# A change to a kernel

A Trainium2 kernel in raw Bass. Each change is traced through the code before it is run; then its result is given, and at the end why.

## The inputs

From the reference program:

~~~python
D_MODEL = 2048
BATCH = 1
SEQ = 512
DEPTH = 1
DEC_BATCH = 8
DEC_SEQ = 8
PAST_LEN = 4096
PAGE_SIZE = 128
D_MIX = D_MODEL
HEAD_DIM = 128
A_WIDTH = D_MIX // 2
A_HEADS = A_WIDTH // HEAD_DIM
B_WIDTH = D_MIX - A_WIDTH
B_GROUPS = B_WIDTH // HEAD_DIM
CHUNK = 128
CONV_W = 3
D_FF = ((8 * D_MODEL) // 3 + 255) // 256 * 256
IN_COLS = 2 * A_WIDTH + 3 * B_WIDTH
EPS = 1e-6
kernel_name = "hybrid_chunk_sgu_shortconv_convffn_step"
_drawn_inputs = setup_inputs
def setup_inputs(seed: int = 0) -> dict:
    key = jax.random.key(seed)
    ks = jax.random.split(key, 24)
    f32 = jnp.float32
    nrm = lambda k, s, sc=1.0: (jax.random.normal(k, s, f32) * sc)
    gain = lambda k, s: 1.0 + 0.1 * jax.random.normal(k, s, f32)
    return {
        "x_prompt": nrm(ks[0], (BATCH, SEQ, D_MODEL)),
        "x_sample": nrm(ks[1], (DEC_BATCH, DEC_SEQ, D_MODEL)),
        "state_conv_mix": nrm(ks[2], (DEPTH, DEC_BATCH, CONV_W - 1, B_WIDTH)),
        "state_conv_ffn": nrm(ks[3], (DEPTH, DEC_BATCH, CONV_W - 1, D_FF)),
        "norm_mix_g": gain(ks[4], (DEPTH, D_MODEL)),
        "w_in": nrm(ks[5], (DEPTH, D_MODEL, IN_COLS), D_MODEL ** -0.5),
        "sgu_norm_g": gain(ks[6], (DEPTH, A_WIDTH)),
        "w_s": nrm(ks[7], (DEPTH, A_HEADS, CHUNK, CHUNK), CHUNK ** -0.5),
        "b_s": gain(ks[8], (DEPTH, A_HEADS, CHUNK)),
        "conv_mix_w": nrm(ks[9], (DEPTH, CONV_W, B_WIDTH), CONV_W ** -0.5),
        "conv_mix_b": nrm(ks[10], (DEPTH, B_WIDTH), 0.01),
        "out_norm_a_g": gain(ks[11], (DEPTH, A_WIDTH)),
        "out_norm_b_g": gain(ks[12], (DEPTH, B_WIDTH)),
        "w_out": nrm(ks[13], (DEPTH, D_MIX, D_MODEL), D_MIX ** -0.5),
        "norm_ffn_g": gain(ks[14], (DEPTH, D_MODEL)),
        "w_gate": nrm(ks[15], (DEPTH, D_MODEL, D_FF), D_MODEL ** -0.5),
        "w_up": nrm(ks[16], (DEPTH, D_MODEL, D_FF), D_MODEL ** -0.5),
        "conv_ffn_w": nrm(ks[17], (DEPTH, CONV_W, D_FF), CONV_W ** -0.5),
        "conv_ffn_b": nrm(ks[18], (DEPTH, D_FF), 0.01),
        "w_down": nrm(ks[19], (DEPTH, D_FF, D_MODEL), D_FF ** -0.5),
        "final_norm_g": gain(ks[20], (D_MODEL,)),
    }
def setup_inputs(seed=0):
    import zlib
    import numpy as np
    out = dict(_drawn_inputs(seed))
    spreads = {}
    factors = {'conv_mix_b': 8.0, 'conv_ffn_b': 8.0}
    for name, (base, spread) in spreads.items():
        noise = np.random.default_rng([zlib.crc32(name.encode()), seed]).standard_normal(out[name].shape)
        drawn = base * np.exp(spread * noise) if base else spread * noise
        out[name] = __import__('jax').numpy.asarray(drawn.astype(out[name].dtype))
    for name, factor in factors.items():
        out[name] = (out[name] * factor).astype(out[name].dtype)
    return out
~~~

## The kernel

This version passes the check below. Parts that the changes do not touch are left out, as marked.

~~~python
from contextlib import ExitStack
import concourse.bass as bass
from concourse import mybir
F32 = mybir.dt.float32
F32R = mybir.dt.float32r
ALU = mybir.AluOpType
ACT = mybir.ActivationFunctionType
ds = bass.ds
P = 128
def build_layer(nc, x_prompt, x_sample, state_conv_mix, state_conv_ffn, norm_mix_g, w_in, sgu_norm_g,
                w_s, b_s, conv_mix_w, conv_mix_b, out_norm_a_g, out_norm_b_g, w_out, norm_ffn_g,
                w_gate, w_up, conv_ffn_w, conv_ffn_b, w_down, final_norm_g,
                y_prompt, y_sample, new_mix_prompt, new_ffn_prompt, new_mix_sample, new_ffn_sample,
                new_chunk_v):
    _, SEQ, DM = x_prompt.shape
    NB, NS, _ = x_sample.shape
    FF = w_gate.shape[2]
    AW = sgu_norm_g.shape[1]
    assert w_s.shape[2] == P and AW % P == 0 and conv_mix_b.shape[1] == AW and DM == 2 * AW
    SAMP = NB * NS
    T = SEQ + SAMP
    HALF = T // 2
    KT = DM // P
    HEADS = AW // P
    TB = SEQ // P
    FT = FF // P
    PK = KT // 2
    PJ = KT // 2
    STD = 4
    PAIRS = FT // 2
    VISITS = KT // 2
    CHUNKS = ((0, 3), (3, 3), (6, 4), (10, 4), (14, 4), (18, 4))
    LAST_V = VISITS * (len(CHUNKS) - 1)
# ... lines 34 to 39 stand in the diff
    N0 = G0 + 4 * STD
    NQ = 7
    N_LAST = N0 + NQ * (FT - STD - 1)
    D0 = N0 + NQ * (FT - STD)
# ... lines 44 to 48 left out
    with ctx:
        def psum(name, shape):
            return ctx.enter_context(nc.psum_tensor(name, shape, F32))
        def sem(name):
            return ctx.enter_context(nc.semaphore(name))
# ... lines 54 to 57 left out
        def sb(name, shape, dt=F32, at=None):
            n = 4
            for s in shape[1:]:
                n *= s
            n = -(-n // 32) * 32
            off = place[0] if at is None else at
            if at is None:
                place[0] += n
                assert place[0] <= base + ARENA, (name, place[0] - base)
            return nc.alloc_sbuf_tensor_at(name, shape, dt, offset=off)
# ... lines 68 to 74 left out
        x_nat = [sb("x_nat0", [P, DM]), sb("x_nat1", [P, DM])]
# ... lines 76 to 95 left out
        assert place[0] <= n_at + 2 * FORM and h_at + 4 * FORM == n_at
        place[0] = n_at + 2 * FORM
        raw_at = place[0]
        raw = sb("raw", [P, 2, PK, P])
        w_hi_at = place[0]
# ... lines 101 to 106 stand in the diff
        vn_at = u_at + 3 * HALF * 4
        vn = sb("vn", [P, T], at=vn_at)
        up_sum = sb("up_sum", [P, T], at=vn_at)
        rms_at = place[0]
        rms = sb("rms", [P, T])
        rb = sb("rb", [P, T])
# ... lines 113 to 123 left out
        ident = sb("ident", [P, P])
# ... lines 125 to 131 left out
        scaled = sb("scaled", [P, T])
# ... lines 133 to 162 left out
        fin_g = [rms, rb]
        fin_sq = [u_gelu, vn]
        G_MIX, G_FFN, G_FIN, G_SGU, G_OUT, MIX_W, MIX_B = 0, 16, 32, 48, 56, 72, 96
        ps = psum("ps", [P, 8, 512])
        def pair(p, half):
            return ps[:, 2 * p + half, 0:HALF]
# ... lines 169 to 171 left out
            return Xr[:, :, :].rearrange("p (j e) (h t) -> p j e h t", e=2, h=2)[:, js, e, half, :]
        T_BANK, SSQ_BANK, MIX_BANK = 4, 5, 6
        t_samp = ps[0:SAMP, 7, 0:128]
# ... lines 175 to 180 stand in the diff
        down_landed = [sem(f"down_landed{i}") for i in range(2)]
        form_landed = [sem(f"form_landed{i}") for i in range(12)]
        s13_ready = sem("s13_ready")
# ... lines 184 to 208 left out
        s2_done = sem("s2_done")
        s4_done = sem("s4_done")
        c11_done = sem("c11_done")
# ... lines 212 to 217 stand in the diff
        vecs_landed = sem("vecs_landed")
        late_landed = sem("late_landed")
        vec_t = sem("vec_t")
        vec_ready = sem("vec_ready")
        x_t = sem("x_t")
        xT_copied = sem("xT_copied")
        xg_ready = sem("xg_ready")
        xhi_ready = sem("xhi_ready")
        xlo_ready = sem("xlo_ready")
# ... lines 227 to 237 left out
        tile_read = sem("tile_read")
# ... lines 239 to 285 left out
        xp, xs = x_prompt[0], x_sample.rearrange("b s d -> (b s) d")
# ... lines 287 to 314 left out
        def act_round(r):
            return ((ue[:, 0:2, :], slice(0, 2)), (ue[:, 0:5:4, :], slice(2, 5, 2)),
                    (ue[:, 1:3, :], slice(3, 7, 3)), (ue[:, 0:1, :], slice(5, 6)))[r]
# ... lines 318 to 325 left out
        block = ctx.enter_context(nc.Block())
        @block.sync
        def _(sp):
# ... lines 329 to 354 stand in the diff
            with sp.Fori(0, HEADS // 2) as i:
                for s in range(2):
                    tile2(w_in, i * 2 + s, i * 4 + (2 * HEADS + 2 * s))
            with sp.Fori(0, HEADS) as i:
                for s, part in enumerate((4, 3, 2)):
                    tile2(w_in, i + part * HEADS, i * 6 + (4 * HEADS + 2 * s))
            with sp.Fori(0, KT) as i:
                tile2(w_out, i, i * 2 + IN_PIECES)
            for half in range(2):
                load(G0 + 2 * half, 0, col(w_gate, 0, half))
                load(G0 + 2 * half + 1, 1, col(w_up, 0, half))
# ... lines 366 to 368 left out
            def quad_loads(i, u, first=False):
                n, f = first_piece(i, u), i * 4 + u
                def part(w, e, dst, landed):
                    sp.dma_start(dst, wpart(w, f, e)).then_inc(landed, 16)
                if first:
                    sp.wait_ge(lo_ready, n - 1)
                    part(w_gate, 0, raw[:, 0], raw_landed[0])
                    sp.wait_ge(b12_read, 1)
                    part(w_up, 0, raw_c[:, :, :], c_landed)
                    part(w_up, 1, raw_d[:, :, :], d_landed)
                    sp.wait_ge(lo_ready, n)
                    part(w_gate, 1, raw[:, 1], raw_landed[1])
                else:
                    sp.wait_ge(sum_done, i * 16 + (u * 4 - 16))
                    part(w_up, 0, raw_c[:, :, :], c_landed)
                    sp.wait_ge(lo_ready, n - 2)
                    part(w_gate, 1, raw[:, 1], raw_landed[1])
                    sp.wait_ge(lo_ready, n - 1)
                    part(w_up, 1, raw_d[:, :, :], d_landed)
                    sp.wait_ge(lo_ready, n)
# ... lines 389 to 394 left out
            for v in range(VISITS * len(CHUNKS)):
                f0, n, g = visit(v)
                if v == 0:
                    sp.wait_ge(stage_b_out, 16 * (PAIRS - 2))
                    sp.wait_ge(sum_done, 4 * (FT - STD) - 1)
                elif v == 1:
                    sp.wait_ge(form_landed[1], 16)
                sp.wait_ge(lo_ready, N_LAST + 4 if v == 0 else D0 if v == 1 else D0 + NQ * (v - 1))
# ... lines 403 to 405 left out
            for n in range(2):
                sp.wait_ge(out_a, n + 1)
                cols = slice(n * AW, (n + 1) * AW)
                sp.dma_start(y_prompt[0][P:2 * P, cols], out_nat[:, 1, cols]).then_inc(stored_sp, 16)
            sp.wait_ge(out_a, 3)
            sp.dma_start(y_prompt[0][3 * P:4 * P, :], out_nat[:, 3, :]).then_inc(stored_sp, 16)
            sp.wait_ge(rows_out, 5 * 16)
            sp.wait_ge(v_out[0], 16 * HEADS // 2)
            sp.wait_ge(v_out[1], 16 * HEADS // 2)
            sp.wait_ge(stored_sp, 3 * 16)
            sp.wait_ge(stored, 4 * 16)
        @block.gpsimd
        def _(pool):
            g = nc.gpsimd
            g.memset(ident[:, :], 0.0).then_inc(consts_ready, 1)
# ... lines 421 to 574 left out
            def sums13(v):
                pool.wait_ge(down_landed[v % 2], 16 * (v // 2 + 1))
                if v == 1:
                    pool.wait_ge(piece_done, D0)
                    pool.wait_ge(s13_ready, 2)
                    pool.wait_ge(lo_ready, D0 + 3)
                g.tensor_tensor(down_sum(v), down_form(v, 6), down_form(v, 5), ALU.add).then_inc(s13_ready, 1)
                g.tensor_tensor(down_form(v, 6), down_form(v, 0), down_form(v, 6), ALU.subtract).then_inc(s13_ready, 1)
# ... lines 583 to 645 left out
            for n in range(2):
                pool.wait_ge(out_d, n + 1)
                cols = slice(n * AW, (n + 1) * AW)
                g.dma_start(y_prompt[0][0:P, cols], out_nat[:, 0, cols]).then_inc(stored, 16)
            pool.wait_ge(out_d, 3)
            g.dma_start(y_sample.rearrange("b s d -> (b s) d"), out_nat[0:SAMP, TB, :]).then_inc(stored, 16)
            pool.wait_ge(out_d, 4)
            g.dma_start(y_prompt[0][2 * P:3 * P, :], out_nat[:, 2, :]).then_inc(stored, 16)
# ... lines 654 to 664 stand in the diff
                if k == 0:
                    act.wait_ge(down_landed[v % 2], 16 * (v // 2 + 1))
                elif k == 1:
                    act.wait_ge(s13_ready, 2 * v + 1)
                elif k in (3, 4):
                    act.wait_ge(s24_ready, 2 * v + k - 2)
                elif k == 6:
# ... lines 672 to 678 stand in the diff
                    act.wait_ge(*prev)
                a.activation(rms[:, 0:SEQ], ps[:, SSQ_BANK, :], ACT.Sqrt, bias=eps_t, scale=scale)
                a.activation(rms[:, SEQ:T], ssq_samp, ACT.Sqrt, bias=eps_t, scale=scale).then_inc(rms_ready, 1)
            act.wait_ge(vec_t, 1)
            a.activation(vecs[:, 0:KT], ps[:, 1, 0:KT], ACT.Copy).then_inc(vec_ready, 1)
            def x_hi(u):
                tb, kq = u // 4, u % 4
                n = P if tb < TB else SAMP
                act.wait_ge(xg_ready, u + 1)
                a.activation(h_hi[:, 4 * kq:4 * kq + 4, tb * P:tb * P + n], xg_of(kq, n),
                             ACT.Copy).then_inc(xhi_ready, 1)
            def x_square(tb):
                n = P if tb < TB else SAMP
                act.wait_ge(x_t, 4 * tb + 4)
                a.activation(x_nat[tb][0:n, :], x_nat[tb][0:n, :], ACT.Square,
                             accum_out=ssq_nat[0:n, tb:tb + 1]).then_inc(ssqn_ready, 1)
            act.wait_ge(consts_ready, 3)
            for tb in range(TB + 1):
                n = P if tb < TB else SAMP
                for kq in range(4):
                    u = 4 * tb + kq
                    x_hi(u)
                    a.activation(X[:, 4 * kq:4 * kq + 4, tb * P:tb * P + n],
                                 ps[:, 4 + kq, 0:4 * n].rearrange("p (k t) -> p k t", k=4),
# ... lines 703 to 720 stand in the diff
            act.wait_ge(ssq_done, 1)
            act.wait_ge(xlo_ready, 4 * (TB + 1))
            a.activation(rb[:, 0:SEQ], ps[:, SSQ_BANK, :], ACT.Copy)
            a.activation(rb[:, SEQ:T], ssq_samp, ACT.Copy).then_inc(rms_ready, 1)
            def gelu_v(i, t):
                act.wait_ge(tile_read, t + 1)
                a.activation(X[:, ds(i, 1), :].rearrange("p a t -> p (a t)"), scaled[:, :],
                             ACT.Gelu_apprx_tanh).then_inc(gelu_done, 1)
            def split2_hi(q, c, done):
                for s in range(2):
                    split_hi(q + s, c + s, (piece_done, done + s))
# ... lines 732 to 740 left out
            for n in range(2):
                a.activation(wsT[:, 4 * n:4 * n + 4, :].rearrange("p h i -> p (h i)"), ps[:, 4 + n, :],
                             ACT.Copy).then_inc(param_ready, 1)
            a.activation(ffnv[:, 0:11, :].rearrange("p r t -> p (r t)"), ps[:, 6, 0:11 * FT],
                         ACT.Copy).then_inc(param_ready, 1)
            a.activation(ffnv[:, 11:, :].rearrange("p r t -> p (r t)"), ps[:, 7, 0:9 * FT],
                         ACT.Copy).then_inc(param_ready, 1)
# ... lines 748 to 752 left out
            def gelu_u(i):
                act.wait_ge(tile_read, i + (HEADS + 1))
                a.activation(u_gelu[:, :], scaled[:, :], ACT.Gelu_apprx_tanh).then_inc(gelu_done, 1)
            def v_store(i, s):
                act.wait_ge(v_t, i + 1)
                a.activation(v_nat[:, s, 0:TB, :].rearrange("p b d -> p (b d)"), ps[:, T_BANK, :], ACT.Copy)
                a.activation(v_nat[0:SAMP, s, TB, :], t_samp, ACT.Copy).then_inc(v_ready, 1)
# ... lines 760 to 784 left out
            def group_b(i, c, first=False, last=False):
# ... lines 786 to 791 left out
                if last:
                    for k in range(2):
                        act.wait_ge(y_ready, k + 1)
                        a.activation(y01[:, k, 0, :], X[:, k, :], ACT.Copy).then_inc(yhi_ready, 1)
# ... lines 796 to 805 left out
            def y_hi(k):
                act.wait_ge(y_ready, k + 1)
                a.activation(h_hi[:, ds(k, 1), :].rearrange("p a t -> p (a t)"),
                             X[:, ds(k, 1), :].rearrange("p a t -> p (a t)"), ACT.Copy).then_inc(yhi_ready, 1)
# ... lines 810 to 821 left out
            def x2_square(half):
# ... lines 823 to 825 left out
                else:
                    act.wait_ge(tile_read, IN_TILES + KT)
                a.activation(sq[:, hs], X[:, KT - 1, hs], ACT.Square).then_inc(xsq_ready, 1)
            def x2_root(half):
                act.wait_ge(ssq_done, 3 + KT + half)
                act.wait_ge(y_ready, KT)
                a.activation(rms[:, half * HALF:(half + 1) * HALF], ps[:, (SSQ_BANK, MIX_BANK)[half], 0:HALF], ACT.Sqrt,
                             bias=eps_t, scale=1.0 / DM).then_inc(rms_ready, 1)
            def quad_hi(half, j):
                act.wait_ge(xn_ready, half * KT + 2 * j + 2)
                a.activation(hq[:, 2 * half:2 * half + 2, 0, j, :], X[:, 2 * j:2 * j + 2, half * HALF:(half + 1) * HALF],
                             ACT.Copy).then_inc(hqhi_ready, 1)
# ... lines 838 to 854 left out
            def act_hi(j, r, first=False):
# ... lines 856 to 862 left out
                if own:
                    if not first:
                        act.wait_ge(stage_b_out, j * 16 - 16)
                elif isinstance(j, int) and j == 0:
                    if not first:
                        act.wait_ge(act_stored, 16 * r)
                else:
                    last = isinstance(j, int) and j == PAIRS - 1
# ... lines 871 to 877 stand in the diff
                return i * 16 + (u * 4 + k - 16)
            def form_hi(i, u, t):
                n = first_piece(i, u) + t
                c = (N0 + NQ * u + t) % 4
                act.wait_ge(piece_done, n - 3)
                if t < 2:
                    act.wait_ge(raw_landed[1 - t], a_landed(i, u))
                elif t == 5:
# ... lines 886 to 888 left out
                a.activation(w_hi[:, c], quad_form(t), ACT.Copy).then_inc(hi_ready, 1)
            def t_form_hi(dst, x, subs):
                for h in range(2):
                    js = slice(4 * h, 4 * h + 4)
                    act.wait_ge(t_sub, subs - 1 + h)
                    a.activation(dst(js), x(js), ACT.Copy).then_inc(t_hi, 1)
            def std_quad(q):
# ... lines 896 to 909 left out
                a.activation(zs[:, :, 2:], samp8(ps[:, b + 1, SEQ - HALF:HALF]), ACT.Copy).then_inc(z_ready, 1)
# ... lines 911 to 937 left out
            def quad(i, u, prev=True, last=False):
# ... lines 939 to 948 left out
                a.activation(snap[:, :], ps[:, b, 0:HALF], ACT.Copy).then_inc(s1_done, 1)
# ... lines 950 to 956 left out
                a.activation(up_sum[:, HALF:T], ps[:, b + 1, 0:HALF], ACT.Copy).then_inc(s5_done, 1)
# ... lines 958 to 993 left out
            def bank_snap(v, n, k, bank, done):
# ... lines 995 to 999 left out
                a.activation(snaps[:, n, :], ps[:, bank, 0:HALF], ACT.Copy).then_inc(done, 1)
            def fill_c(v):
# ... lines 1002 to 1007 left out
                a.activation(ps[:, banks(v)[2], 0:HALF], X[:, 2 * gv, 0:HALF], ACT.Copy).then_inc(c_filled, 1)
            def fill_d(v):
                gv = v % VISITS
                act.wait_ge(bank_read, 3 * (v - 1) + 3 if v > LAST_V else 3 * (v - 2) + 3)
                a.activation(ps[:, banks(v)[3], 0:HALF], X[:, 2 * gv + 1, 0:HALF], ACT.Copy, scale=-1.0).then_inc(d_filled, 1)
# ... lines 1013 to 1016 left out
            def last_tile(j, read):
# ... lines 1018 to 1026 left out
                a.activation(fin_g[j % 2][:, :], X[:, j, :], ACT.Copy, scale=vecs[:, G_FIN + j:G_FIN + j + 1]).then_inc(fg_ready, 1)
# ... lines 1028 to 1060 left out
            a.activation(rms_nat[0:SAMP, TB:TB + 1], ps[0:SAMP, 0, TB:TB + 1], ACT.Sqrt, bias=eps_t[0:SAMP],
                         scale=1.0 / DM).then_inc(frms_ready, 1)
            act.wait_ge(frrms_ready, 1)
            act.wait_ge(f_ready, KT)
            for tb, cols in ((1, slice(0, AW)), (1, slice(AW, DM)), (3, slice(0, DM))):
                a.activation(out_nat[:, tb, cols], out_nat[:, tb, cols], ACT.Copy,
                             scale=rms_nat[:, tb:tb + 1]).then_inc(out_a, 1)
        @block.vector
        def _(dve):
# ... lines 1070 to 1072 left out
            def split_lo(q, c):
                dve.wait_ge(hi_ready, q + 1)
                v.tensor_tensor(w_lo[:, c % 4], raw[:, c % 2], w_hi[:, c % 4].bitcast(F32),
                                ALU.subtract).then_inc(lo_ready, 1)
# ... lines 1077 to 1085 stand in the diff
            dve.wait_ge(consts_ready, 2)
            v.tensor_copy(ones_r[:, :], mix_rows[:, :, :].rearrange("p r t -> p (r t)")[:, 0:P]).then_inc(ones_ready, 1)
            def x_lo(u):
                tb, kq = u // 4, u % 4
                n = P if tb < TB else SAMP
                at = (slice(None), slice(4 * kq, 4 * kq + 4), slice(tb * P, tb * P + n))
                dve.wait_ge(xhi_ready, u + 1)
                v.tensor_tensor(h_lo[at], xg_of(kq, n), h_hi[at].bitcast(F32), ALU.subtract).then_inc(xlo_ready, 1)
            dve.wait_ge(vec_ready, 1)
            for tb in range(TB + 1):
                n = P if tb < TB else SAMP
                for kq in range(4):
                    u = 4 * tb + kq
                    dve.wait_ge(x_t, u + 1)
                    if tb >= 1:
                        dve.wait_ge(xlo_ready, u - 3)
# ... lines 1102 to 1113 stand in the diff
                n = P if tb < TB else SAMP
                v.tensor_tensor_reduce(x_nat[tb][0:n, :], x_nat[tb][0:n, :], x_nat[tb][0:n, :], 1.0, 0.0, ALU.mult, ALU.add,
                                       ssq_nat[0:n, tb:tb + 1]).then_inc(ssqd_ready, 1)
            v.tensor_copy(sel[:, :, :], ident[:, 0:NS].rearrange("p (a j) -> p a j", a=1).broadcast_to([P, NB, NS])
                          ).then_inc(sel_ready, 1)
            dve.wait_ge(nat_ready, 1)
            v.reciprocal(rms_nat, rms_nat).then_inc(rrms_ready, 1)
            dve.wait_ge(rrms_ready, 1)
            for tb in range(TB + 1):
                n = P if tb < TB else SAMP
# ... lines 1124 to 1134 stand in the diff
            with dve.Fori(1, HEADS // 2) as i:
                for s in range(2):
                    v_tile(i * 2 + s, s)
                    split2_lo(i * 4 + (2 * s + 4), 2 * s)
            dve.wait_ge(corner_done, 1)
            v.tensor_tensor(ws_blk[:, :, :, :],
                            ps[0:SAMP, 4, 0:SAMP].rearrange("p (h a i) -> p h a i", h=HEADS, a=1).broadcast_to([SAMP, HEADS, NB, NS]),
                            blk_mask.rearrange("p (a b c) -> p a b c", a=1, c=1).broadcast_to([SAMP, HEADS, NB, NS]),
                            ALU.mult).then_inc(blk_ready, 1)
            def norm_v(i):
                v.scalar_tensor_tensor(out=vn[:, :], in0=row(X, i), scalar=vecs[:, ds(i + G_SGU, 1)],
                                       in1=rv[:, :], op0=ALU.mult, op1=ALU.mult).then_inc(vn_ready, 1)
            def square_y(n):
                dve.wait_ge(y_raw, n + 1)
                dve.wait_ge(ssq_done, n + 2)
                v.tensor_tensor(sq[:, :], row(X, n), row(X, n), ALU.mult).then_inc(y_sq, 1)
            def split_square(n):
# ... lines 1152 to 1154 left out
                v.tensor_tensor(sq_lo[:, :], sq[:, :], sq_hi[:, :].bitcast(F32), ALU.subtract).then_inc(y_sq, 1)
            def norm_y(n):
                reciprocal_rms_inplace(n)
                v.scalar_tensor_tensor(out=row(X, n), in0=row(X, n), scalar=vecs[:, ds(n + G_OUT, 1)],
                                       in1=rms[:, :], op0=ALU.mult, op1=ALU.mult).then_inc(y_ready, 1)
# ... lines 1160 to 1162 left out
            def gate_a(i):
# ... lines 1164 to 1172 left out
                v.tensor_tensor(row(X, i), prod[:, :], u_gelu[:, :], ALU.mult).then_inc(y_raw, 1)
# ... lines 1174 to 1578 left out
            v.reciprocal(rms_nat[0:SAMP, TB:TB + 1], rms_nat[0:SAMP, TB:TB + 1]).then_inc(frrms_ready, 1)
            dve.wait_ge(frrms_ready, 1)
            dve.wait_ge(f_ready, KT)
            for tb, cols in ((0, slice(0, AW)), (0, slice(AW, DM)), (TB, slice(0, DM)), (2, slice(0, DM))):
                n = P if tb < TB else SAMP
                v.tensor_scalar(out_nat[0:n, tb, cols], out_nat[0:n, tb, cols], rms_nat[0:n, tb:tb + 1], None,
                                ALU.mult).then_inc(out_d, 1)
        @block.tensor
        def _(pe):
            te = nc.tensor
            def three(out, whi, wlo, xhi, xlo, start, stop):
                te.matmul(out, whi, xhi, start=start, stop=False)
                te.matmul(out, whi, xlo, start=False, stop=False)
                return te.matmul(out, wlo, xhi, start=False, stop=stop)
            def b_tile(kk, cols, y):
                return (y01[:, kk, 0, cols], y01[:, kk, 1, cols]) if y and kk < 2 else (h_hi[:, kk, cols], h_lo[:, kk, cols])
            def gemm(q, c, p, q1=None, mid=None, q3=None, y=False, half_done=None):
                for half in range(2):
                    cols = slice(half * HALF, (half + 1) * HALF)
                    for s in range(2):
                        if half == 0:
                            pe.wait_ge(lo_ready, q + s + 1)
                        for k in range(PK):
                            kk = s * PK + k
                            last = three(pair(p, half), w_hi[:, (c + s) % 4, k, :], w_lo[:, (c + s) % 4, k, :],
                                         *b_tile(kk, cols, y), kk == 0, kk == KT - 1)
                        if half == 1:
                            last.then_inc(piece_done, 1)
                        elif s == 1 and half_done is not None:
                            last.then_inc(half_done, 1)
# ... lines 1609 to 1611 left out
            def gemm2_by_k(q, ready, after):
                for kk in range(KT):
                    s, k = kk // PK, kk % PK
                    pe.wait_ge(ready, kk + 1)
                    for tile in range(2):
                        c = 2 * tile + s
                        if k == 0:
                            pe.wait_ge(lo_ready, q + c + 1)
                        if kk == 0 and tile == 1:
                            pe.wait_ge(tile_read, IN_TILES)
                        for half in range(2):
                            cols = slice(half * HALF, (half + 1) * HALF)
                            last = three(pair(tile, half), w_hi[:, c, k, :], w_lo[:, c, k, :],
                                         *b_tile(kk, cols, True), kk == 0, kk == KT - 1)
                        if k == PK - 1:
                            last.then_inc(piece_done, 1)
                    if kk in after:
                        after[kk]()
            def ssq(src):
                te.matmul(ps[:, SSQ_BANK, :], ones[:, :], src[:, 0:SEQ], start=True, stop=True)
                te.matmul(ssq_samp, ones[:, :], src[:, SEQ:T], start=True, stop=True).then_inc(ssq_done, 1)
# ... lines 1633 to 1652 stand in the diff
            def spread_x_ssq():
                pe.wait_ge(diag_ready, 1)
                for tb in range(TB):
                    te.matmul(ps[:, SSQ_BANK, tb * P:(tb + 1) * P], ones[:, :], sq[:, tb * P:(tb + 1) * P],
                              start=True, stop=True)
                te.matmul(ssq_samp, ones[0:SAMP, :], sq[0:SAMP, SEQ:T], start=True, stop=True).then_inc(ssq_done, 1)
            def params_t():
                pe.wait_ge(late_landed, 5 * 16)
                pe.wait_ge(rms_ready, 1)
                for h in range(HEADS):
                    te.transpose(ps[:, 4 + h // 4, (h % 4) * P:(h % 4 + 1) * P], ws_nat[:, h, :], ident[:, :])
                for r in range(4 + 2 * NB):
                    b, c = (6, r) if r < 11 else (7, r - 11)
                    last = te.transpose(ps[:, b, c * FT:(c + 1) * FT], ffn_nat[:, r, :], ident[0:FT, 0:FT])
                last.then_inc(param_t, 1)
            def corner():
                pe.wait_ge(ws_masked, 1)
                pe.wait_ge(sel_ready, 1)
# ... lines 1671 to 1680 stand in the diff
                    for s in range(2):
                        c = 2 * tile + s
                        if half == 0:
# ... lines 1684 to 1697 stand in the diff
            with pe.Fori(2, HEADS // 2) as i:
                for s in range(2):
                    pe.wait_ge(tile_read, i * 2 + (s - 1))
                    gemm(i * 4 + 2 * s, 2 * s, s)
            def v_transposes(i, first=False):
                pe.wait_ge(vn_ready, i + 1)
                if not first:
                    pe.wait_ge(v_ready, i)
                    pe.wait_ge(mix_read, i)
                for b in range(TB):
                    te.transpose(ps[:, T_BANK, b * P:(b + 1) * P], vn[:, b * P:(b + 1) * P], ident[:, :])
                te.transpose(t_samp, vn[:, SEQ:T], ident[:, :]).then_inc(v_t, 1)
# ... lines 1710 to 1718 left out
            def y_ssq(n):
# ... lines 1720 to 1722 left out
                for cols, out in ((slice(0, SEQ), ps[:, SSQ_BANK, :]), (slice(SEQ, T), ssq_samp)):
                    te.matmul(out, ones_r[:, :], sq_hi[:, cols], start=True, stop=False)
                    last = te.matmul(out, ones_r[:, :], sq_lo[:, cols], start=False, stop=True)
                last.then_inc(ssq_done, 1)
# ... lines 1727 to 1730 left out
            pe.wait_ge(tile_read, HEADS - 1)
            gemm(q0, 0, 0, mid=v_ssq)
            pe.wait_ge(tile_read, HEADS)
# ... lines 1734 to 1736 left out
            def step_u(i, s, q):
                pe.wait_ge(tile_read, i + (HEADS - 1))
# ... lines 1739 to 1746 left out
            def group_b(t, q, c, mids):
                for s in range(3):
                    pe.wait_ge(tile_read, t + (s - 1))
                    gemm(q + 2 * s, c + 2 * s, (c // 2 + s) % 2, mid=mids[s])
            step_u(HEADS, 0, 4 * HEADS)
            pe.wait_ge(tile_read, 2 * HEADS)
# ... lines 1753 to 1756 left out
            pe.wait_ge(tile_read, 2 * HEADS + 1)
# ... lines 1758 to 1763 left out
            pe.wait_ge(tile_read, IN_TILES - 1)
# ... lines 1765 to 1767 left out
            pe.wait_ge(tile_read, IN_TILES + 2)
            gemm(IN_PIECES + 6, 2, 1, y=True)
            with pe.Fori(2, KT // 2 - 1) as i:
                for s in range(2):
                    pe.wait_ge(tile_read, i * 2 + (IN_TILES - 1 + s))
                    gemm(i * 4 + (IN_PIECES + 2 * s), 2 * s, s, y=True)
            def x2_ssq(half):
                cols = slice(half * HALF, (half + 1) * HALF)
# ... lines 1776 to 1787 left out
            def first_quad():
                for half in range(2):
                    for s in range(2):
                        for k in range(PK):
                            kk = s * PK + k
                            e, j = kk % 2, kk // 2
                            pe.wait_ge(hq_ready, half * PJ + j + 1)
                            for tile in range(2):
# ... lines 1796 to 1798 left out
                                last = three(ps[:, 2 * tile + half, 0:HALF], w_hi[:, c, k, :], w_lo[:, c, k, :],
# ... lines 1800 to 1802 left out
            def std_quad(q):
# ... lines 1804 to 1807 left out
                for tile, half in ((0, 1), (1, 1), (0, 0), (1, 0)) if q == STD - 1 else ((0, 0), (0, 1), (1, 0), (1, 1)):
                    for s in range(2):
# ... lines 1810 to 1812 left out
                        for k in range(PK):
                            kk = s * PK + k
                            e, j = kk % 2, kk // 2
                            last = three(ps[:, b + 2 * tile + half, 0:HALF], w_hi[:, c, k, :], w_lo[:, c, k, :],
# ... lines 1817 to 1833 left out
            def product(i, u, t, bank, start, stop):
# ... lines 1835 to 1837 left out
                for j in range(PJ):
# ... lines 1839 to 1841 left out
                    last = te.matmul(out, w_lo[:, c, j, :], b_form(t, 0, j), start=False, stop=stop and j == PJ - 1,
# ... lines 1843 to 1882 left out
            def down_product(vi, k, bank, start, stop):
# ... lines 1884 to 1891 left out
                for j in range(n):
                    te.matmul(out, dw_hi[:, m % 4, j, :], act_f[:, j, 0, :], start=start and j == 0, stop=False, skip_group_check=True)
                    te.matmul(out, dw_hi[:, m % 4, j, :], act_f[:, j, 1, :], start=False, stop=False, skip_group_check=True)
                    last = te.matmul(out, dw_lo[:, m % 4, j, :], act_f[:, j, 0, :], start=False, stop=stop and j == n - 1,
# ... lines 1896 to 1942 left out
            for tb in range(TB + 1):
                n = P if tb < TB else SAMP
                last = te.matmul(ps[0:n, 0, tb:tb + 1], facc[:, tb * P:tb * P + n], ones[:, 0:1], start=True, stop=True)
# ... lines 1946 to 1967 left out
~~~

## The check

Each version is built for the chip and then run in the instruction-level simulator with its race detector on. The run must end, and the outputs must be finite and agree with the reference within bounds. A version can fail by a data race, a semaphore race, a deadlock, NaN or inf, wrong values, a read of memory that it has not written, or a refusal by the build. The simulator fills memory that was never written with NaN and refuses most reads of bytes that still belong to an earlier tile.

## Change 1, to the kernel above

~~~diff
--- before.py
+++ after.py
@@ -34,6 +34,7 @@
     X2_CHUNK = 2
     LATE_ROUNDS = {25: 1, 27: 2, 29: 3}
     JM = 4
+    FIRST = 256
     IN_TILES = w_in.shape[2] // P
     IN_PIECES = 2 * IN_TILES
     G0 = IN_PIECES + 2 * KT
@@ -101,6 +102,7 @@
         w_hi = sb("w_hi", [P, 4, PK, P], F32R)
         w_lo_at = place[0]
         w_lo = sb("w_lo", [P, 4, PK, P], F32R)
+        raw_first = sb("raw_first", [P, 2, PK, P], at=w_lo_at + 2 * PK * P * 4)
         u_at = place[0]
         ue = sb("ue", [P, 5, HALF])
         u_gelu = sb("u_gelu", [P, T], at=u_at)
@@ -175,6 +177,7 @@
         ssq_samp = ps[:, 7, 128:192]
         mix_samp = ps[:, 7, 192:256]
         raw_landed = [sem(f"raw_landed{i}") for i in range(2)]
+        first_landed = [sem(f"first_landed{i}") for i in range(4)]
         hi_ready = sem("hi_ready")
         lo_ready = sem("lo_ready")
         piece_done = sem("piece_done")
@@ -212,6 +215,7 @@
         quad_read = sem("quad_read")
         act_stored = sem("act_stored")
         x_back = [sem(f"x_back{i}") for i in range(VISITS)]
+        xnat_half = sem("xnat_half")
         xnat_landed = [sem(f"xnat_landed{i}") for i in range(TB + 1)]
         consts_ready = sem("consts_ready")
         gain_landed = sem("gain_landed")
@@ -329,26 +333,26 @@
             def load(q, c, src, first=False):
                 if not first:
                     sp.wait_ge(lo_ready, q - 1)
-                dst = raw[:, c % 2]
+                dst = raw_first[:, c - 2] if first and c >= 2 else raw[:, c % 2]
                 if len(src.shape) == 3 and src.shape[2] != P:
                     dst = dst.rearrange("p (k j) c -> p k (j c)", k=4)
-                sp.dma_start(dst, src).then_inc(raw_landed[c % 2], 16)
+                sp.dma_start(dst, src).then_inc(first_landed[c] if first else raw_landed[c % 2], 16)
             def col(w, n, half):
                 return w[0][half * PK * P:(half + 1) * PK * P, ds(n * P, P)].rearrange("(k p) c -> p k c", p=P)
             def wpart(w, f, e):
                 return w[0].rearrange("(j e p) c -> e p j c", e=2, p=P)[e][:, :, ds(f * P, P)]
             def tile2(w, n, q, first=False):
                 for half in range(2):
-                    load(q + half, half, col(w, n, half), first=first)
+                    load(q + half, q + half if first else half, col(w, n, half), first=first)
+            sp.dma_start(x_nat[0][:, 0:AW], xp[0:P, 0:AW]).then_inc(xnat_half, 16)
             sp.dma_start(vec_nat[0:KT, :], norm_mix_g[0].rearrange("(t c) -> t c", c=P)).then_inc(gain_landed, 16)
-            for tb in range(TB + 1):
-                if tb < TB:
-                    sp.dma_start(x_nat[tb][:, :], xp[tb * P:(tb + 1) * P, :]).then_inc(xnat_landed[tb], 16)
-                else:
-                    sp.dma_start(x_nat[tb][0:SAMP, :], xs).then_inc(xnat_landed[tb], 16)
-                if tb == 2:
-                    tile2(w_in, HEADS, 0, first=True)
-            tile2(w_in, HEADS + 1, 2)
+            sp.dma_start(x_nat[0][:, AW:DM], xp[0:P, AW:DM]).then_inc(xnat_landed[0], 16)
+            sp.dma_start(x_nat[1][:, :], xp[P:2 * P, :]).then_inc(xnat_landed[1], 16)
+            tile2(w_in, HEADS, 0, first=True)
+            for tb in (2, 3):
+                sp.dma_start(x_nat[tb][:, :], xp[tb * P:(tb + 1) * P, :]).then_inc(xnat_landed[tb], 16)
+            tile2(w_in, HEADS + 1, 2, first=True)
+            sp.dma_start(x_nat[TB][0:SAMP, :], xs).then_inc(xnat_landed[TB], 16)
             with sp.Fori(1, HEADS // 2) as i:
                 for s in range(2):
                     tile2(w_in, i * 2 + (HEADS + s), i * 4 + 2 * s)
@@ -654,11 +658,14 @@
         @block.scalar
         def _(act):
             a = nc.scalar
-            def split_hi(q, c, free=None):
+            def split_hi(q, c, free=None, src=None):
                 if free is not None:
                     act.wait_ge(*free)
-                act.wait_ge(raw_landed[c % 2], landed(q, c))
-                a.activation(w_hi[:, c % 4], raw[:, c % 2], ACT.Copy).then_inc(hi_ready, 1)
+                if src is None:
+                    act.wait_ge(raw_landed[c % 2], landed(q, c))
+                else:
+                    act.wait_ge(first_landed[c], 16)
+                a.activation(w_hi[:, c % 4], raw[:, c % 2] if src is None else src, ACT.Copy).then_inc(hi_ready, 1)
             def down_hi(m):
                 v, k = m // NQ, m % NQ
                 act.wait_ge(piece_done, D0 + m - 3)
@@ -672,7 +679,7 @@
                     act.wait_ge(s13_ready, 2 * v + 2)
                 a.activation(dw_hi[:, m % 4, 0:visit(v)[1]], down_form(v, k), ACT.Copy).then_inc(hi_ready, 1)
             def landed(q, c):
-                return (q - c % 2) * 8 + 16
+                return (q - c % 2) * 8 - 16
             def root(n, scale, prev):
                 act.wait_ge(ssq_done, n)
                 if prev is not None:
@@ -703,18 +710,16 @@
                                  ACT.Copy).then_inc(xT_copied, 1)
                 if tb == 1:
                     for c in range(2):
-                        split_hi(c, c)
-                elif tb == 2:
-                    for c in range(2, 4):
-                        split_hi(c, c)
+                        split_hi(c, c, src=raw[:, c])
                     act.wait_ge(vec_t, 2)
                     a.activation(vecs[:, KT:], ps[:, 2, KT:104], ACT.Copy).then_inc(vec_ready, 1)
                     a.activation(mixst[:, :, :].rearrange("p r t -> p (r t)"), ps[:, 2, 128:256],
                                  ACT.Copy).then_inc(vec_ready, 1)
-                elif tb == 3:
-                    x_square(0)
-                    x_square(1)
-            x_square(2)
+                elif tb == 2:
+                    for c in range(2, 4):
+                        split_hi(c, c, src=raw_first[:, c - 2])
+            for tb in range(3):
+                x_square(tb)
             act.wait_ge(ssqn_ready, 3)
             act.wait_ge(ssqd_ready, 2)
             a.activation(rms_nat, ssq_nat, ACT.Sqrt, bias=eps_t, scale=1.0 / DM).then_inc(nat_ready, 1)
@@ -871,7 +876,7 @@
                     act.wait_ge(act_stored, j * 48 + 16 * (r + 1 - (r == 3 and not last)))
                 a.activation(st[:, :, 0, :], act_round(r)[0], ACT.Copy).then_inc(acthi_ready, 1)
             def a_landed(i, u):
-                return i * 64 + (u * 16 + 16 * (G0 // 2 + 2 * STD + 1) - 64)
+                return i * 64 + (u * 16 + 16 * (G0 // 2 + 2 * STD - 1) - 64)
             def cd_landed(i, u):
                 return i * 64 + (u * 16 + 16 - 64)
             def sums(i, u, k):
@@ -1077,9 +1082,13 @@
             def split2_lo(q, c):
                 for s in range(2):
                     split_lo(q + s, c + s)
-            def times_rb(dst, p, done):
-                v.tensor_tensor(dst[:, 0:HALF], pair(p, 0), rb[:, 0:HALF], ALU.mult)
-                v.tensor_tensor(dst[:, HALF:T], pair(p, 1), rb[:, HALF:T], ALU.mult).then_inc(done, 1)
+            def first_lo(c):
+                dve.wait_ge(hi_ready, c + 1)
+                src = raw_first[:, c - 2] if c >= 2 else raw[:, c]
+                v.tensor_tensor(w_lo[:, c], src, w_hi[:, c].bitcast(F32), ALU.subtract).then_inc(lo_ready, 1)
+            def times_rb(dst, p, done, at=HALF):
+                v.tensor_tensor(dst[:, 0:at], ps[:, 2 * p, 0:at], rb[:, 0:at], ALU.mult)
+                v.tensor_tensor(dst[:, at:T], ps[:, 2 * p + 1, 0:T - at], rb[:, at:T], ALU.mult).then_inc(done, 1)
             def reciprocal_rms(n, dst):
                 dve.wait_ge(rms_ready, n)
                 v.reciprocal(dst[:, :], rms[:, :]).then_inc(rrms_ready, 1)
@@ -1102,12 +1111,12 @@
                     gain = vecs[:, G_MIX + 4 * kq:G_MIX + 4 * kq + 4].rearrange("p (k a) -> p k a", a=1).broadcast_to([P, 4, n])
                     v.tensor_tensor(xg_of(kq, n), ps[:, 4 + kq, 0:4 * n].rearrange("p (k t) -> p k t", k=4), gain,
                                     ALU.mult).then_inc(xg_ready, 1)
-                    if u >= 1 and u != 12:
+                    if u >= 1 and u not in (8, 12):
                         x_lo(u - 1)
-                    if u in (8, 11):
-                        if u == 11:
-                            x_lo(u)
-                        split2_lo(0 if u == 8 else 2, 0 if u == 8 else 2)
+                    if u in (7, 11):
+                        x_lo(u)
+                        for c in range(2):
+                            first_lo(c if u == 7 else 2 + c)
             x_lo(4 * TB + 3)
             dve.wait_ge(consts_ready, 7)
             for tb in range(TB - 1, TB + 1):
@@ -1124,11 +1133,11 @@
                 d = v.tensor_scalar(sq[0:n, tb * P:tb * P + n], ident[0:n, 0:n], rms_nat[0:n, tb:tb + 1], None, ALU.mult)
             d.then_inc(diag_ready, 1)
             dve.wait_ge(rms_ready, 1)
-            def v_tile(t, s, first=False):
+            def v_tile(t, s, first=None):
                 dve.wait_ge(piece_done, t * 2 + 2)
                 if not first:
                     dve.wait_ge(gelu_done, t)
-                times_rb(scaled, s, tile_read)
+                times_rb(scaled, s, tile_read, FIRST if first is not None else HALF)
             for t in range(2):
                 v_tile(t, t, first=t == 0)
                 split2_lo(2 * t + 4, 2 * t)
@@ -1633,20 +1642,22 @@
             pe.wait_ge(consts_ready, 4)
             pe.wait_ge(gain_landed, 16)
             te.transpose(ps[:, 1, 0:KT], vec_nat[0:KT, :], ident[0:KT, 0:KT]).then_inc(vec_t, 1)
-            def x_transposes(tb):
+            def x_transposes(u):
+                tb, kq = u // 4, u % 4
                 n = P if tb < TB else SAMP
-                pe.wait_ge(xnat_landed[tb], 16)
-                for kq in range(4):
-                    u = 4 * tb + kq
-                    if tb >= 1:
-                        pe.wait_ge(xT_copied, u - 3)
-                    for k in range(4):
-                        last = te.transpose(ps[:, 4 + kq, k * n:(k + 1) * n],
-                                            x_nat[tb][0:n, (4 * kq + k) * P:(4 * kq + k + 1) * P], ident[0:n, 0:n])
-                    last.then_inc(x_t, 1)
-            for tb in range(TB):
-                x_transposes(tb)
-                if tb == 2:
+                if u == 0:
+                    pe.wait_ge(xnat_half, 16)
+                elif u == 2 or (u >= 4 and kq == 0):
+                    pe.wait_ge(xnat_landed[tb], 16)
+                if tb >= 1:
+                    pe.wait_ge(xT_copied, u - 3)
+                for k in range(4):
+                    last = te.transpose(ps[:, 4 + kq, k * n:(k + 1) * n],
+                                        x_nat[tb][0:n, (4 * kq + k) * P:(4 * kq + k + 1) * P], ident[0:n, 0:n])
+                last.then_inc(x_t, 1)
+            for u in range(12):
+                x_transposes(u)
+                if u == 7:
                     pe.wait_ge(vecs_landed, 8 * 16)
                     te.transpose(ps[:, 2, 0:104], vec_nat[0:104, :], ident[0:104, 0:104])
                     te.transpose(ps[:, 2, 128:256], mixst_nat[:, :], ident[:, :]).then_inc(vec_t, 1)
@@ -1671,10 +1682,11 @@
                 pe.wait_ge(param_ready, 4)
                 te.matmul(ps[0:SAMP, 4, 0:SAMP], sel[:, :, :].rearrange("p b j -> p (b j)"), wsT[:, :, 0:NS],
                           start=True, stop=True).then_inc(corner_done, 1)
-            assert HALF <= 3 * P
+            assert FIRST <= 2 * P and T - FIRST <= 512
+            late_x = {(0, 8): 12, (0, 12): 13, (0, 15): 14, (1, 2): 15, (1, 8): 16, (1, 11): 17, (1, 13): 18, (1, 15): 19}
             for half in range(2):
-                cols = slice(half * HALF, (half + 1) * HALF)
-                pe.wait_ge(xlo_ready, 4 * 3 if half == 0 else 4 * (TB + 1))
+                cols = slice(0, FIRST) if half == 0 else slice(FIRST, T)
+                pe.wait_ge(xlo_ready, 4 * 2 if half == 0 else 4 * (TB + 1))
                 for tile in range(2):
                     if half == 0 and tile == 1:
                         pe.wait_ge(vec_ready, 3)
@@ -1684,14 +1696,14 @@
                             pe.wait_ge(lo_ready, c + 1)
                         for k in range(PK):
                             kk = s * PK + k
-                            last = three(pair(tile, half), w_hi[:, c, k, :], w_lo[:, c, k, :],
+                            last = three(ps[:, 2 * tile + half, 0:cols.stop - cols.start], w_hi[:, c, k, :], w_lo[:, c, k, :],
                                          h_hi[:, kk, cols], h_lo[:, kk, cols], kk == 0, kk == KT - 1)
+                            if half == 0 and (tile, kk) in late_x:
+                                x_transposes(late_x[tile, kk])
                         if half == 1:
                             last.then_inc(piece_done, 1)
                         if half == 1 and c == 2:
                             spread_x_ssq()
-                    if half == 0 and tile == 0:
-                        x_transposes(TB)
             for t in (2, 3):
                 pe.wait_ge(tile_read, t - 1)
                 gemm(2 * t, 2 * t, t % 2, mid=params_t if t == 2 else corner)
~~~

### Trace

1. Hunks in order.
 - `FIRST = 256`.
 - `raw_first` aliases part of `w_lo`.
 - New semaphores: `first_landed[0..3]` and `xnat_half`.
 - SP: the first four weight pieces get own semaphores, x block 0 arrives in two halves, and pieces 2 and 3 lose their `lo_ready` wait.
 - ACT: `split_hi` takes a `src`, `landed` and `a_landed` drop by 32, and splits and squares move.
 - DVE: `first_lo`, a column split in `times_rb`, the x_lo schedule, and the `first` argument of `v_tile`.
 - PE: `x_transposes(u)` per unit, `late_x` inside the first GEMM, and a 256/320 column split.

2. `raw_first` bytes. PK = 8, so one piece is 8*128*4 = 4096 bytes, and the offset `w_lo_at + 2 * PK * P * 4` is +8192. `raw_first[:, 0]` is exactly `w_lo[:, 2]`, and `raw_first[:, 1]` is exactly `w_lo[:, 3]`. `place` does not grow. `u_at` is still `place[0]` after `w_lo`, so nothing shifts.

3. Does `first_lo(2)` destroy its own source? It reads `raw_first[:, 0]` and writes `w_lo[:, 2]`, the same addresses element for element. The Trainium skill's trouble with overlapping operands concerns partial overlap in a 2-port mode. `tensor_tensor` has no 2-port mode, and this overlap is exact. ACT's read of the source precedes it through `hi_ready` >= 3, and piece 3 has `hi_ready` >= 4. PE reads the slots only after `lo_ready` 3 and 4. The DMA writes have no wait, but the printed earlier writers of slots 2 and 3 are none: the first former write was the split itself. Full overwrite before each matmul read closes this.

4. Does any unprinted early tenant of slots 2 and 3 collide with the unguarded DMA? The allocations on the left-out lines decide that. `x_nat` blocks live until the squares, past the time when w_lo is written, so they cannot sit there. The xg scratch also outlives the old u == 11 split. No printed name overlaps.

5. Landing counts. Pieces 0 to 3 use `first_landed[c]`, each raised once to 16 and waited at 16. In `tile2(..., 2, first=True)`, c is 2 and 3, giving `raw_first` 0 and 1. The first raise of `raw_landed[0]` is now q = 4: `landed(4,0)` = 32-16 = 16. For q = 5, c = 1: (5-1)*8-16 = 16. For q = 6: 32. Two loads per parity vanished, one for q in {0,1} and one for q in {2,3}, thus 32 counts. `a_landed` goes from +1 to -1 inside 16*(...), also 32. Waits on `raw_landed` in left-out lines cannot be checked; all printed ones agree.

6. Reload of raw. Piece 4 waits `lo_ready` 3 and piece 5 waits 4. Both imply that lo 0 and lo 1 are done, which in turn followed ACT's reads. The next load on the same semaphore, q = 6, waits `lo_ready` 5, so no two loads share a wait.

7. x block 0. `u == 0` waits `xnat_half`. Units 0 and 1 read columns 0..1023, and AW is 1024. `u == 2` starts at column 1024 and waits `xnat_landed[0]`. Units 4, 8, 12 and 16 wait their own block. Complete.

8. DVE schedule. u = 1..6 do x_lo(0..5); u = 7 does x_lo(6), x_lo(7), then pieces 0 and 1. u = 8 skips, and u = 9, 10 do 8, 9. u = 11 does 10, 11, then pieces 2 and 3. u = 12 skips, u = 13..19 do 12..18, and the trailing call does 19. Each appears once, in order. The wait `xlo_ready >= u - 3` at u = 8 needs 5 and 8 exist; at u = 12 it needs 9 and 12 exist.

9. Deadlock around u = 7. DVE waits `hi_ready` 1, which ACT raises after x_hi(7), the copy of unit 7 and `first_landed[0]`. ACT then waits `vec_t` 2, which PE raises after u = 7 and `vecs_landed`. PE's u = 8 needs `xT_copied` 5, already due. At u = 11, ACT needs `xg_ready` 12, which DVE raises before `first_lo(2)`. No cycle there.

10. Late transposes. Half 0 waits `xlo_ready` 8, which covers columns 0..255. Tile 0 needs `lo_ready` 1 and 2, given at DVE's u = 7. Unit 12 follows kk = 8, and 13 and 14 follow kk = 12 and 15. Tile 1 waits `vec_ready` 3, raised after ACT's tb 1, and `lo_ready` 3, given at u = 11. Neither depends on unit 15. Then 15..19 follow kk = 2, 8, 11, 13, 15. Unit 16 needs `xT_copied` 13, from unit 12, already transposed; unit 19 needs 16, from unit 15. All 20 units precede half 1, whose wait for `xlo_ready` 20 is therefore reachable.

11. Banks. Late transposes use banks 4..7; the open groups use 0 and 2. Clearing of written bits is per bank and quadrant, so the groups survive. Reuse of banks 4..7 is held by `xT_copied` u-3, and ACT's copy itself follows `xg_ready`, so DVE's read is covered too. Bank 2's vector transposes are read before `vec_ready` 3; bank 1's use in half 1 comes after that same wait.

12. Concurrent h writes. ACT and DVE write columns from 256 up while PE reads 0..255: disjoint. Half 1 reads 256..575 after all 20.

13. Column split. T is 576, so half 1 has 320 columns, within one bank. `v_tile(t, t, first=t == 0)` gives True and False, both not None, so tiles 0 and 1 use 256. Is the gelu wait kept? `not False` holds for t = 1, so yes. The loop passes None, which selects 288 and keeps the wait. Tiles 2 onward come from `gemm` with HALF. Matches.

14. Squares. `x_square(0..2)` follow `x_t` 4, 8, 12, after every transpose of those blocks; DVE squares blocks 3 and 4 after `x_t` 20. The spread sum in half 1 needs `diag_ready`, which needs no later PE work. Its banks 5 and 7 were copied out by ACT before `nat_ready`. `piece_done` still rises four times in half 1.

15. Weighing. Nothing printed fails. The riskiest new access is the unguarded DMA into `w_lo` slots 2 and 3, later overwritten in place; `dve.wait_ge(hi_ready, c + 1)` in `first_lo` closes the reuse. What remains is unseen waits on `raw_landed` and unseen aliases. The forecast is that the run ends with matching values.

Verdict before the run: it passes the check (chance of passing: 86 in 100).

### Result

The version passed the check.

## Why change 1 passed

A near version failed with a semaphore race:

~~~text
SemaphoreRace: Activation (I-1646) waits for semaphore $100 raw_landed0 >= 16, which can be met by SP (I-134) (incremented it to 16) and also by SP (I-138) (incremented it to 32): on hardware the wait may pass after either.
~~~

From that version to this one:

~~~diff
--- before.py
+++ after.py
@@ -178,4 +178,5 @@
         mix_samp = ps[:, 7, 192:256]
         raw_landed = [sem(f"raw_landed{i}") for i in range(2)]
+        first_landed = [sem(f"first_landed{i}") for i in range(4)]
         hi_ready = sem("hi_ready")
         lo_ready = sem("lo_ready")
@@ -336,5 +337,5 @@
                 if len(src.shape) == 3 and src.shape[2] != P:
                     dst = dst.rearrange("p (k j) c -> p k (j c)", k=4)
-                sp.dma_start(dst, src).then_inc(raw_landed[c % 2], 16)
+                sp.dma_start(dst, src).then_inc(first_landed[c] if first else raw_landed[c % 2], 16)
             def col(w, n, half):
                 return w[0][half * PK * P:(half + 1) * PK * P, ds(n * P, P)].rearrange("(k p) c -> p k c", p=P)
@@ -661,5 +662,8 @@
                 if free is not None:
                     act.wait_ge(*free)
-                act.wait_ge(raw_landed[c % 2], landed(q, c))
+                if src is None:
+                    act.wait_ge(raw_landed[c % 2], landed(q, c))
+                else:
+                    act.wait_ge(first_landed[c], 16)
                 a.activation(w_hi[:, c % 4], raw[:, c % 2] if src is None else src, ACT.Copy).then_inc(hi_ready, 1)
             def down_hi(m):
@@ -676,5 +680,5 @@
                 a.activation(dw_hi[:, m % 4, 0:visit(v)[1]], down_form(v, k), ACT.Copy).then_inc(hi_ready, 1)
             def landed(q, c):
-                return (q - c % 2) * 8 + 16
+                return (q - c % 2) * 8 - 16
             def root(n, scale, prev):
                 act.wait_ge(ssq_done, n)
@@ -707,5 +711,5 @@
                 if tb == 1:
                     for c in range(2):
-                        split_hi(c, c)
+                        split_hi(c, c, src=raw[:, c])
                     act.wait_ge(vec_t, 2)
                     a.activation(vecs[:, KT:], ps[:, 2, KT:104], ACT.Copy).then_inc(vec_ready, 1)
@@ -873,5 +877,5 @@
                 a.activation(st[:, :, 0, :], act_round(r)[0], ACT.Copy).then_inc(acthi_ready, 1)
             def a_landed(i, u):
-                return i * 64 + (u * 16 + 16 * (G0 // 2 + 2 * STD + 1) - 64)
+                return i * 64 + (u * 16 + 16 * (G0 // 2 + 2 * STD - 1) - 64)
             def cd_landed(i, u):
                 return i * 64 + (u * 16 + 16 - 64)
~~~

The place most easily broken is the landing count of the first four weight pieces. Before the change, piece 2 was loaded with `sp.wait_ge(lo_ready, q - 1)`, so `lo_ready` 1 had to come first. That follows `hi_ready` 1, hence ACT's wait on `raw_landed[0]`. Now `first=True` skips that wait, and pieces 0 and 2 can be in flight together in `raw` and `raw_first`.

In the near version both raised `raw_landed[c % 2]`. The message shows `raw_landed0 >= 16` met by I-134, which raised it to 16, or by I-138, which raised it to 32. These are likely the loads of pieces 0 and 2. The rule behind the message: an increment that a wait does not count must be ordered after the wait or after the increments that it counts, and here the second load was ordered after neither. The Trainium skill's DMA page agrees: increments of two DMAs sharing a semaphore can mix, so 16 does not prove that the first landed. On a chip ACT could split stale bytes (not run).

Here `first_landed[c] if first else raw_landed[c % 2]` gives each of the four pieces its own semaphore, raised once to 16. The later counts follow: `landed(4, 0)` is 16, and `a_landed` drops by 32, two loads per parity. The load of piece 6 waits for `lo_ready` 5, which follows ACT's wait for piece 4, so `raw_landed[0]` is again ordered.

The trace in hindsight. The forecast was right. Step 5 decided it: "Pieces 0 to 3 use `first_landed[c]`, each raised once to 16 and waited at 16", with 32 counts removed per parity. Step 6 closed the later loads on the shared semaphores. Step 5 did not name the race that separate semaphores avert, and step 15 ranked the in-place `w_lo` slots as riskier. Step 4 rested on left-out allocations and guessed where the xg scratch lies; step 5 left unseen waits on `raw_landed` open. The pass settles both doubts for the simulator's check.

To carry over. When a change drops the wait that kept two DMA loads apart, check whether both still raise one semaphore. If they get separate ones, recount every later threshold on the old semaphore.
